# A change to a kernel

A Trainium2 kernel in raw Bass. Each change is traced through the code before it is run; then its result is given, and at the end why.

## The inputs

From the reference program:

~~~python
D_MODEL = 1024
BATCH = 1
SEQ = 1024
DEPTH = 2
ML_HEADS = 4
ML_DK = 64
ML_DV = 128
ML_CHUNK = 64
CONV_K = 4
GLA_HEADS = 4
GLA_DK = 64
GLA_DV = 128
GLA_CHUNK = 64
GLA_LOWRANK = 16
GLA_TAU = 16.0
ML_QK_W = ML_HEADS * ML_DK
ML_V_W = ML_HEADS * ML_DV
GLA_QK_W = GLA_HEADS * GLA_DK
GLA_V_W = GLA_HEADS * GLA_DV
AB_SPLITS = (2 * ML_QK_W, ML_V_W, ML_V_W, ML_HEADS, ML_HEADS, GLA_QK_W, GLA_QK_W, GLA_V_W, GLA_V_W, GLA_LOWRANK)
AB_IN = sum(AB_SPLITS)
AB_OUT = ML_V_W + GLA_V_W
SWA_Q_HEADS = 16
SWA_KV_HEADS = 2
SWA_HEAD_DIM = 64
SWA_GROUP = SWA_Q_HEADS // SWA_KV_HEADS
WINDOW = 128
ROT_DIM = SWA_HEAD_DIM // 4
ROPE_THETA = 500000.0
QKV_W = (SWA_Q_HEADS + 2 * SWA_KV_HEADS) * SWA_HEAD_DIM
N_GROUPS = 4
EXPERTS_PER_GROUP = 8
N_EXPERTS = N_GROUPS * EXPERTS_PER_GROUP
TOP_K = 2
D_FF_EXPERT = 512
MOE_BLOCK = 128
EPS = 1e-6
kernel_name = "hybrid_mlstm_gla_swa_hmoe"
F32 = jnp.float32
~~~

The reference program's inputs, by name, type and shape:

~~~text
x: float32 [1, 1024, 1024]
positions: int32 [1, 1024]
mix_norm: float32 [2, 1024]
ffn_norm: float32 [2, 1024]
final_norm: float32 [1024]
ab_w_in: float32 [1, 1024, 3096]
ab_conv_w: float32 [1, 4, 512]
ab_conv_b: float32 [1, 512]
ml_igate_b: float32 [1, 4]
ml_fgate_b: float32 [1, 4]
ml_head_norm: float32 [1, 512]
gla_w_lr_up: float32 [1, 16, 256]
gla_gate_b: float32 [1, 256]
gla_head_norm: float32 [1, 512]
ab_w_out: float32 [1, 1024, 1024]
swa_w_qkv: float32 [1, 1024, 1280]
swa_b_qkv: float32 [1, 1280]
swa_sinks: float32 [1, 16]
swa_w_o: float32 [1, 1024, 1024]
swa_b_o: float32 [1, 1024]
router_group_w: float32 [2, 1024, 4]
router_group_b: float32 [2, 4]
router_expert_w: float32 [2, 1024, 32]
router_expert_b: float32 [2, 32]
expert_w_gate: float32 [2, 32, 1024, 512]
expert_w_up: float32 [2, 32, 1024, 512]
expert_w_down: float32 [2, 32, 512, 1024]
~~~

## The kernel

This version passes the check below. Parts that the changes do not touch are left out, as marked.

~~~python
from contextlib import ExitStack
import concourse.bass as bass
from concourse import mybir
F32 = mybir.dt.float32
F32R = mybir.dt.float32r
I32 = mybir.dt.int32
U32 = mybir.dt.uint32
ALU = mybir.AluOpType
ACT = mybir.ActivationFunctionType
AX = mybir.AxisListType
ds = bass.ds
P = 128
BANK = 512
# ... lines 14 to 30 left out
class Memory:
# ... lines 32 to 43 left out
    def ps(self, name, shape, dtype=F32):
        return self.ctx.enter_context(self.nc.psum_tensor(f"{self.prefix}_{name}", shape, dtype))
# ... lines 46 to 57 left out
class Routing:
# ... lines 59 to 64 left out
    def scratch(self, x, exact, y):
# ... lines 66 to 68 left out
        self.both, self.before = (exact[:, at:at + 128].rearrange("p (t e) -> p t e", t=4) for at in (768, 896))
# ... lines 70 to 100 left out
        last = v.tensor_scalar(R.before[:, 0], R.hot[:, 0, 0], 0.0, None, ALU.mult)
    else:
        last = v.tensor_tensor(R.before[:, t % 4], R.before[:, (t - 1) % 4].bitcast(F32), R.both[:, (t - 1) % 4].bitcast(F32), ALU.add)
# ... lines 104 to 112 left out
def mark_slots(v, dve, c, R, t):
# ... lines 114 to 118 left out
    v.tensor_tensor(R.level, R.reached[:, :, 0:LEVELS], R.reached[:, :, 1:], ALU.subtract)
# ... lines 120 to 128 left out
        last = v.tensor_scalar(R.slot_hot[:, k], c["iota"][:], R.slot[:, k:k + 1], None, ALU.is_equal)
# ... lines 130 to 135 left out
        last = mm(entered, R.slot_hot[:, k], R.block_hot[:, k].rearrange("p l n -> p (l n)"), start=(k == 0), stop=(k == 1))
# ... lines 137 to 158 left out
def split_tensor(mem, name, shape):
# ... lines 160 to 174 left out
            self.x_rows = [mem.sb(f"x_rows{j}", [P, 1024]) for j in range(2)]
def experts(nc, keeper, c, A, layer, R, logits, weight, u_rows, y_rows, raw, raw_ready, over, after, ahead):
    E, UNITS, RAW, SPLIT = N_EXPERTS, 12, len(raw), 4
    last_pair = E // 2 - 1
    by_partition = lambda name: A[name][layer].rearrange("e (p a k) n -> e a p k n", p=P, a=2)
    w_gate, w_up = by_partition("expert_w_gate"), by_partition("expert_w_up")
    w_down = A["expert_w_down"][layer].rearrange("e (a k p) n -> e a p k n", p=P, a=2)
    with ExitStack() as ctx:
        mem = Memory(nc, ctx, f"exp{layer}", keeper)
        two = lambda name, shape, dt=F32: [mem.sb(f"{name}{j}", shape, dt) for j in range(2)]
        split = [split_tensor(mem, f"w{s}", [P, 2048]) for s in range(SPLIT)]
        x_rows = two("x_rows", [P, 1024])
        x_hi, x_lo = split_tensor(mem, "x", [P, 8, P])
        split = [(ahead.w_hi[u] if u < 2 else hi, lo) for u, (hi, lo) in enumerate(split)]
        x_rows = ahead.x_rows
        weighted, tiles = layer == 1, 8 if layer == 1 else 1
        y = two("y", [P, 1024])
        with ExitStack() as under:
            last_parts = Memory(nc, under, f"exp{layer}l", keeper).sb("last_parts", [P, 1024])
        (last_hi, last_lo), hot = split_tensor(mem, "last", [P, 1024]), mem.sb("hot", [P, 8, P], F32R)
        hid_hi, hid_lo = split_tensor(mem, "hid", [P, 4, P])
        silu, hid = mem.sb("silu", [P, BANK]), mem.sb("hid", [P, BANK])
        rows_u, rows_y = R.rows_u, R.rows_y
        g_top, g_sum, g_shift, top = mem.sb("g_top", [P, 8]), mem.sb("g_sum", [P, 8]), mem.sb("g_shift", [P, 8, 4]), mem.sb("top", [P, 2, 8])
        late, w_last, token, tokens, w_slot = mem.sb("late", [P, 2, 8]), mem.sb("w_last", [P, 8]), mem.sb("token", [P, 1]), mem.sb("tokens", [P, 8]), mem.sb("w_slot", [P, 1])
# ... lines 200 to 206 stand in the diff
        gathered, scattered = ahead.gathered, [mem.sem(f"scattered{j}") for j in range(2)]
        lo_ready = [mem.sem(f"lo_ready{s}") for s in range(SPLIT)]
        unit_done, x_turned_s, x_hi_s, x_cols_s, silu_done, hid_ready, hid_turned_s, hid_hi_s, hid_cols_s, y_copied, y_free = (
            mem.sem(x) for x in ("unit_done", "x_turned", "x_hi", "x_cols", "silu_done", "hid_ready",
                                 "hid_turned", "hid_hi", "hid_cols", "y_copied", "y_free"))
        row_halves = (slice(0, BANK), slice(BANK, 1024))
        by_token_half = lambda x: x.rearrange("p k (h n) -> p h k n", h=2)
        hi_ready = ahead.hi_ready
        number = lambda unit: unit[0] * UNITS + (4 + unit[1])
        raw_slot = lambda unit: (4 + unit[1]) % RAW
        split_slot = lambda unit: (4 + unit[1]) % SPLIT
        loaded_count = lambda unit: (unit[0] * (UNITS // RAW) + (4 + unit[1]) // RAW + 1) * 16
        lo_count = lambda unit: unit[0] * (UNITS // SPLIT) + (4 + unit[1]) // SPLIT + 2
        done_count = lambda unit: number(unit) + 1 + SPLIT
        def sync(sp):
            def load(unit, src):
                s = raw_slot(unit)
                sp.wait_ge(lo_ready[split_slot((0, unit[1] - RAW))], lo_count((unit[0], unit[1] - RAW)))
                dst = raw[s][:].rearrange("p (k n) -> p k n", k=src.shape[1])
                sp.dma_start(dst, src).then_inc(raw_ready[s], 16)
            def gate_of(e, pair, u):
                for half in range(2):
                    load((pair, u + half), w_gate[e, half])
            def up_then_down(e, pair, u):
                for half in range(2):
# ... lines 232 to 278 left out
        def tensor(pe):
            pe.sem_inc(unit_done, SPLIT)
            pe.sem_inc(hid_turned_s, 1)
            def turn(out, rows, k):
                for h in range(2):
                    half = slice(64 * h, 64 * h + 64)
                    last = nc.tensor.transpose(out[:, h, k], rows[half, k * P:(k + 1) * P], c["ident"][half, half])
                return last
            def turn_x(j):
                for k in range(8):
                    last = turn(x_turned, x_rows[j], k)
# ... lines 290 to 293 left out
                w_hi, w_lo = (part[:].rearrange("p (k n) -> p k n", k=K) for part in split[s])
                hi, lo = x_parts
                for k in range(K):
                    for n, out in enumerate(outs):
                        cols = slice(n * BANK, (n + 1) * BANK)
                        for t, (x, w) in enumerate(((hi, w_hi), (hi, w_lo), (lo, w_hi))):
                            if turned_next and k == K - 1 and n == len(outs) - 1 and t == 2:
                                pe.wait_ge(*turned_next)
                            last = nc.tensor.matmul(out, x[:, k0 + k], w[:, k, cols], start=(first and k == 0 and t == 0),
                                                    stop=(last_unit and k == K - 1 and t == 2))
                last.then_inc(unit_done, 1)
            def gate_up(e, unit, rows_next=None):
                pair, u = unit
                pe.wait_ge(x_cols_s, e + 1)
                pe.wait_ge(hid_ready, e + 1)
                for m, out in enumerate((gate_out, up_out)):
                    for half in range(2):
                        multiply((pair, u + 2 * m + half), (x_hi, x_lo), 4 * half, 4, [out[:]], half == 0, half == 1,
                                 rows_next if (m, half) == (1, 1) else None)
            def down_of(e, unit, hid_next=None):
                pair, u = unit
                pe.wait_ge(hid_cols_s, e + 1)
                pe.wait_ge(y_copied, e + 1)
                for half in range(2):
                    multiply((pair, u + half), (hid_hi, hid_lo), 2 * half, 2, [y_out[:, 0:BANK], y_out[:, BANK:]], half == 0, half == 1,
# ... lines 319 to 325 stand in the diff
                pe.wait_ge(diag_made, 1)
                for half in range(2):
                    last = nc.tensor.matmul(y_out[:, half * BANK:(half + 1) * BANK], c["ones"][:],
                                            x_diag[half], start=True, stop=True)
                last.then_inc(spread, 1)
            over.tensor(pe)
            for k in range(24):
                nc.tensor.transpose(first_x_turned[:, k % 4], c["ident"][:], c["ident"][:])
            pe.wait_ge(gathered[0], 16)
            for half in range(2):
                for k in range(4 * half, 4 * half + 4):
                    last = nc.tensor.transpose(first_x_turned[:, k], x_rows[0][:, k * P:(k + 1) * P], c["ident"][:])
                last.then_inc((first_turned, x_turned_s)[half], 1)
            pe.wait_ge(hid_ready, 1)
            for m, out in enumerate((gate_out, up_out)):
                for half in range(2):
                    if m == 0:
                        pe.wait_ge((first_lo, x_cols_s)[half], 1)
                    elif half == 1:
                        turn_x(1)
                    multiply((-1, 8 + 2 * m + half), (x_hi, x_lo), 4 * half, 4, [out[:]], half == 0, half == 1,
                             (gathered[1], 16) if (m, half) == (1, 0) else None)
            pe.wait_ge(hid_ready, 2)
            turn_hid()
            if weighted:
                spread_weights()
            with pe.Fori(0, last_pair) as pair:
                for q in range(2):
                    e = 2 * pair + 1 + q
                    gate_up(e, (pair, 6 * q), (gathered[q], 16 * pair + 32))
                    turn_x(q)
                    down_of(e - 1, (pair, 6 * q + 4), (hid_ready, e + 2))
                    turn_hid()
            gate_up(E - 1, (last_pair, 0))
            down_of(E - 2, (last_pair, 4), (hid_ready, E + 1))
            turn_hid()
            for k in range(14):
                nc.tensor.transpose(first_x_turned[:, k % 4], c["ident"][:], c["ident"][:])
            down_of(E - 1, (last_pair, 6))
        def scalar(act):
            def make_hi(unit):
                act.wait_ge(raw_ready[raw_slot(unit)], loaded_count(unit))
                act.wait_ge(unit_done, number(unit) + 1)
                nc.scalar.activation(split[split_slot(unit)][0][:], raw[raw_slot(unit)][:], ACT.Copy).then_inc(hi_ready, 1)
            def x_high(e):
                act.wait_ge(x_turned_s, e + 1)
                nc.scalar.activation(by_token_half(x_hi[:]), x_turned[:], ACT.Copy).then_inc(x_hi_s, 1)
            def silu_of(e, gate_unit):
                act.wait_ge(unit_done, done_count(gate_unit))
                act.wait_ge(hid_ready, e + 1)
# ... lines 376 to 382 stand in the diff
                nc.scalar.activation(y[j][:], y_out[:], ACT.Copy).then_inc(y_copied, 1)
            over.scalar(act)
            act.wait_ge(shifted, 1)
            nc.scalar.activation(g_shift[:], g_shift[:], ACT.Exp)
            nc.scalar.activation(top[:, 1], top[:, 1], ACT.Exp).then_inc(powered, 1)
            for half, (turned, done) in enumerate(((first_turned, first_hi), (x_turned_s, x_hi_s))):
                act.wait_ge(turned, 1)
                nc.scalar.activation(x_hi[:, 4 * half:4 * half + 4], first_x_turned[:, 4 * half:4 * half + 4], ACT.Copy).then_inc(done, 1)
            for u in range(10, 13):
                make_hi((-1, u))
            silu_of(0, (-1, 9))
            act.wait_ge(unit_done, done_count((-1, 11)))
            x_high(1)
            make_hi((-1, 13))
            hid_high(0)
            make_hi((-1, 14))
            with act.Fori(0, last_pair) as pair:
                for q in range(2):
                    e, u = 2 * pair + 1 + q, 6 * q
                    make_hi((pair, u + 3))
                    make_hi((pair, u + 4))
                    silu_of(e, (pair, u + 1))
                    make_hi((pair, u + 5))
                    make_hi((pair, u + 6))
                    make_hi((pair, u + 7))
# ... lines 408 to 415 left out
                make_hi((last_pair, u))
            copy_y(E - 2, 0, (last_pair, 5))
            hid_high(E - 1)
            after.scalar_early(act)
            act.wait_ge(unit_done, done_count((last_pair, 7)))
            for cols in row_halves:
                nc.scalar.activation(last_hi[:, cols], y_out[:, cols], ACT.Copy, scale=w_slot[:] if weighted else 1.0).then_inc(last_hi_made, 1)
            if not weighted:
                act.wait_ge(last_made, 2)
                copy_y(E - 1, 1, (last_pair, 7))
        def vector(dve):
            for s in range(SPLIT):
                dve.sem_inc(lo_ready[s], 1)
            dve.sem_inc(hid_ready, 1)
            def make_lo(unit):
                dve.wait_ge(hi_ready, number(unit) + 1)
                hi, lo = split[split_slot(unit)]
                nc.vector.tensor_tensor(lo[:], raw[raw_slot(unit)][:], hi[:].bitcast(F32), ALU.subtract).then_inc(lo_ready[split_slot(unit)], 1)
            def x_low(e):
                dve.wait_ge(x_hi_s, e + 1)
                nc.vector.tensor_tensor(by_token_half(x_lo[:]), x_turned[:], by_token_half(x_hi[:].bitcast(F32)), ALU.subtract).then_inc(x_cols_s, 1)
            def silu_times_up(e, up_unit):
                dve.wait_ge(unit_done, done_count(up_unit))
                dve.wait_ge(silu_done, e + 1)
                dve.wait_ge(hid_turned_s, e + 1)
# ... lines 441 to 447 stand in the diff
            v.tensor_tensor(top[:, 1], R.top[:, 1], R.top[:, 0], ALU.subtract)
            dve.drain()
            v.tensor_tensor(g_shift[:], logits[:, :, 0:4], bc(g_top[:], 2, 4), ALU.subtract).then_inc(shifted, 1)
            make_lo((-1, 8))
            make_lo((-1, 9))
            for half, (made, done) in enumerate(((first_hi, first_lo), (x_hi_s, x_cols_s))):
                part = slice(4 * half, 4 * half + 4)
                dve.wait_ge(made, 1)
                v.tensor_tensor(x_lo[:, part], first_x_turned[:, part], x_hi[:, part].bitcast(F32), ALU.subtract).then_inc(done, 1)
            v.memset(y[1][:], 0.0).then_inc(zeroed, 1)
            make_lo((-1, 10))
            make_lo((-1, 11))
            dve.wait_ge(powered, 1)
            v.tensor_reduce(g_sum[:], g_shift[:], AX.X, ALU.add)
            v.tensor_scalar(top[:, 0], top[:, 1], 1.0, None, ALU.add)
            dve.drain()
            v.tensor_tensor(top[:, 0], top[:, 0], g_sum[:], ALU.mult)
            dve.drain()
            v.reciprocal(weight[:, 0], top[:, 0])
            v.tensor_copy(token[:], rows_u[:, E - 1:E])
            dve.drain()
            v.tensor_tensor(weight[:, 1], weight[:, 0], top[:, 1], ALU.mult)
            v.tensor_scalar(tokens[:], c["limits"][:, 0:8], -1.0, token[:], ALU.mult, ALU.add)
            dve.drain()
            v.tensor_tensor(late[:], weight[:], R.late[:], ALU.mult)
            dve.drain()
            v.tensor_tensor(w_last[:], late[:, 0], late[:, 1], ALU.add)
            if weighted:
                dve.drain()
                v.tensor_tensor(last_parts[:].rearrange("p (t n) -> p t n", t=8), bc(c["ident"][:], 1, 8), bc(w_last[:], 2, P), ALU.mult)\
# ... lines 478 to 489 left out
            if weighted:
                dve.wait_ge(spread, 1)
                dve.drain()
                v.tensor_tensor(last_parts[:], hot[:].bitcast(F32).rearrange("p t n -> p (t n)"), y_out[:], ALU.mult).then_inc(y_copied, 1)
# ... lines 494 to 512 left out
            for half, cols in enumerate(row_halves):
                dve.wait_ge(last_hi_made, half + 1)
                if weighted:
                    last = v.scalar_tensor_tensor(last_lo[:, cols], y_out[:, cols], w_slot[:], last_hi[:, cols].bitcast(F32), ALU.mult, ALU.subtract)
                else:
                    last = v.tensor_tensor(last_lo[:, cols], y_out[:, cols], last_hi[:, cols].bitcast(F32), ALU.subtract)
# ... lines 519 to 542 left out
def experts_over(nc, keeper, c, A, layer, R, u_rows, y_rows):
# ... lines 544 to 547 left out
    with ExitStack() as ctx:
        mem = Memory(nc, ctx, f"over{layer}", keeper)
        mem.sb("first", [P, 3 * 2048])
        x_rows, x_cols = mem.sb("x_rows", [P, 1024]), mem.sb("x_cols", [P, 8, P])
        silu, hid, y = mem.sb("silu", [P, BANK]), mem.sb("hid", [P, BANK]), mem.sb("y", [P, 1024])
# ... lines 553 to 556 left out
        x_turned, gate_out, up_out = mem.ps("x_turned", [P, 8, P]), mem.ps("gate_out", [P, BANK]), mem.ps("up_out", [P, BANK])
        hid_turned, y_out = mem.ps("hid_turned", [P, 4, P]), mem.ps("y_out", [P, 1024])
# ... lines 559 to 598 left out
        def tensor(pe):
            pe.sem_inc(s["y_made"], 1)
            def body(b, e):
                pe.wait_ge(s["gathered"], 16 * b + 16)
                for k in range(8):
                    last = nc.tensor.transpose(x_turned[:, k], x_rows[:, k * P:(k + 1) * P], c["ident"][:])
# ... lines 605 to 612 left out
                for k in range(4):
                    last = nc.tensor.transpose(hid_turned[:, k], hid[:, k * P:(k + 1) * P], c["ident"][:])
                last.then_inc(s["hid_turned_"], 1)
                pe.wait_ge(s["hid_cols_"], b + 1)
                for half in range(2):
                    for k in range(4):
                        last = nc.tensor.matmul(y_out[:, half * BANK:(half + 1) * BANK], hid_cols[:, k],
# ... lines 620 to 622 left out
        def scalar(act):
            def body(b, e):
# ... lines 625 to 628 left out
                nc.scalar.activation(y[:], y_out[:], ACT.Copy).then_inc(s["y_copied"], 1)
            each_block(act, body)
        def vector(dve):
            def body(b, e):
# ... lines 633 to 637 left out
                nc.vector.tensor_tensor(hid[:], silu[:], up_out[:], ALU.mult).then_inc(s["hid_"], 1)
                dve.wait_ge(s["hid_turned_"], b + 1)
                nc.vector.tensor_copy(hid_cols[:], hid_turned[:]).then_inc(s["hid_cols_"], 1)
# ... lines 641 to 679 left out
def make_constants(nc, mem, A):
    c = {}
    for name, shape, dt in (
        ("ident", [P, P], F32), ("tri", [P, P], F32), ("tri_strict", [P, P], F32R), ("ones_exact", [P, P], F32R),
# ... lines 684 to 696 left out
    at, row_loads = 0, []
    for name, src, n in params:
        row_loads.append((c["channel_rows"][at:at + n, :], src.rearrange("(k p) -> k p", p=P)))
        c[name] = c["by_channel"][:, at:at + n]
        if name == "ml_gain":
            c["y_gain"] = c["by_channel"][:, at:at + 8]
        at += n
# ... lines 704 to 715 left out
def fill_patterns(nc, c, pool):
    for name, value in (("ident", 0.0), ("eps", EPS), ("ones_exact", 1.0), ("tri", 1.0), ("tri_gla", 1.0 / GLA_TAU),
# ... lines 718 to 723 left out
    for name, (pattern, step), op, fill in (
        ("ident", down, ALU.not_equal, 1.0), ("tri", up, ALU.is_ge, 0.0),
# ... lines 726 to 736 left out
    nc.gpsimd.tensor_tensor(c["tri_strict"][:], c["tri"][:], c["ident"][:], ALU.subtract)
# ... lines 738 to 745 left out
def layer0(nc, c, A, h, row_loads, const_loads, logits, router, gate_rows, u_rows, R, raw_ring, ring_ready, ahead):
    T, SLOTS, RAW, UNITS = 8, 3, 3, 9
    with ExitStack() as ctx:
        ahead.place(nc, 0, None)
        mem = Memory(nc, ctx, "l0")
# ... lines 751 to 787 left out
        grow, shrink, acc = h[:, 3:5], h[:, 5:7], h[:, 7]
# ... lines 789 to 794 left out
        part_of = lambda at, n: prep[:, at:at + T * n].rearrange("p (t n) -> p t n", t=T)
# ... lines 796 to 803 left out
        pairs = [mem.ps(f"pair{j}", [P, 1024]) for j in range(4)]
# ... lines 805 to 846 left out
        with nc.Block() as block:
# ... lines 848 to 917 left out
            def _(pool):
# ... lines 919 to 934 left out
                g.tensor_tensor(small_lo, by_kind, small_hi.bitcast(F32), ALU.subtract).then_inc(s["small_split"], 1)
# ... lines 936 to 940 left out
                g.tensor_tensor(alpha_flat, alpha_flat, z_log, ALU.subtract).then_inc(s["la_made"], 1)
# ... lines 942 to 971 left out
            def _(pe):
                mm = nc.tensor.matmul
                pe.wait_ge(s["filled"], 1)
                def early_turns(n):
                    for k in range(n):
                        nc.tensor.transpose(bank(3)[:, (k % 4) * P:(k % 4 + 1) * P], c["ident"][:], c["ident"][:])
                def turn_x(t):
# ... lines 979 to 982 left out
                    for k in range(8):
                        last = nc.tensor.transpose(x_turned[t % 2][:, k], rows[t % 2][:, k * P:(k + 1) * P], c["ident"][:])
# ... lines 985 to 995 left out
                def group_part(g, k):
# ... lines 997 to 1013 left out
                    at = place(8 * slab + k)
                    for j in range(2):
                        out = bank(2 * (g % 2) + j)
                        for n, (w, u) in enumerate(((unit_hi, u_hi), (unit_hi, u_lo), (unit_lo, u_hi))):
                            if slab < 2:
                                half, m = quarter // 2, 2 * (quarter % 2) + j
                                last = mm(out, w[:, at, m * P:(m + 1) * P], u[:, 4 * half:4 * half + 4, k], start=(k == 0 and n == 0), stop=(k == 7 and n == 2))
                            else:
                                last = mm(out, u[:, 2 * quarter + j, k], w[:, at], start=(k == 0 and n == 0), stop=(k == 7 and n == 2))
# ... lines 1023 to 1026 left out
                def turn_if():
                    pe.wait_ge(s["small_copied"], 4)
                    rows_ = slice(IF_HIGH, IF_LOW + 8)
                    for t in range(T):
                        last = nc.tensor.transpose(if_turned[:, t], small_cols[rows_, span(t)], c["ident"][rows_, rows_])
# ... lines 1032 to 1043 left out
                def spread_r(t):
# ... lines 1045 to 1047 left out
                    for head in range(4):
                        last = nc.tensor.transpose(bank(6 + t % 2)[:, span(head)], bc(r[:, t, head], 1, P), c["ident"][:])
# ... lines 1050 to 1082 left out
                def turn_keys(t):
# ... lines 1084 to 1088 left out
                    for a in range(2):
                        nc.tensor.transpose(C_[:, a * P:(a + 1) * P], qk[:, 2 + a, span(t)], c["ident"][:])
                    for a in range(2):
                        last = nc.tensor.transpose(C_[:, 256 + a * P:256 + (a + 1) * P], k_end[t % 2][:, a], c["ident"][:])
                    last.then_inc(s["k_turned"], 1)
                def turn_prob(t):
                    pe.wait_ge(s["prob_made"], t + 1)
                    pe.wait_ge(s["k_end_copied"], t + 1)
                    for j in range(4):
                        last = nc.tensor.transpose(C_[:, j * P:(j + 1) * P], prob[:, j * P:(j + 1) * P], c["ident"][:])
# ... lines 1099 to 1127 left out
                def ml_intra(t):
# ... lines 1129 to 1131 left out
                    for head in range(4):
                        at = 2 * (head % 2) + head // 2
                        last = mm(AB[:, head * DV:(head + 1) * DV], prob_t[:, at * P:(at + 1) * P], value(t, 0, head * DV, (head + 1) * DV), start=True, stop=True)
                    last.then_inc(s["ml_made"], 1)
                def gla_intra(t):
                    pe.wait_ge(s["s_even_made"], t + 1)
                    for head in range(4):
                        a, half = head // 2, head % 2
                        at = 2 * half + a
                        mm(gla_out[:, half, a], att[:, at * P:(at + 1) * P], value(t, 1, head * DV, (head + 1) * DV),
# ... lines 1142 to 1151 left out
                def turn_out(u, half):
# ... lines 1153 to 1168 left out
                    for k in range(4 * half, 4 * half + 4):
                        last = nc.tensor.transpose(out_bank(u, half)[:, (k % 4) * P:(k % 4 + 1) * P], h[:, u, k * P:(k + 1) * P], c["ident"][:])
# ... lines 1171 to 1191 left out
                def turn_rows(u, half):
# ... lines 1193 to 1202 left out
                    for k in range(4 * half, 4 * half + 4):
                        last = nc.tensor.transpose(row_bank(u, half)[:, (k % 4) * P:(k % 4 + 1) * P], h[:, u, k * P:(k + 1) * P], c["ident"][:])
# ... lines 1205 to 1278 left out
                def idle_turns(n):
                    for k in range(n):
                        nc.tensor.transpose(ODD[:, (k % 4) * P:(k % 4 + 1) * P], c["ident"][:], c["ident"][:])
# ... lines 1282 to 1320 left out
                nc.tensor.transpose(bank(0)[:, 0:60], c["channel_rows"][:], c["ident"][0:60, 0:60]).then_inc(s["by_channel_turned"], 1)
# ... lines 1322 to 1361 left out
            def _(act):
# ... lines 1363 to 1371 left out
                def u_high(t):
                    act.wait_ge(s["turned_u"], t + 1)
                    a.activation(u_hi[:, t], x_turned[t % 2], ACT.Copy).then_inc(s["u_hi_made"], 1)
                def unit_high(i):
# ... lines 1376 to 1383 left out
                    a.activation(unit_hi[:, place(i)], raw[i % RAW][:], ACT.Copy, scale=c["mix_gain0"][:, i % 8:i % 8 + 1]).then_inc(s["unit_hi_made"], 1)
                def copy_small(half):
# ... lines 1386 to 1389 left out
                    for rows_ in (slice(0, LR_LOW + LOWRANK), slice(IF_HIGH, IF_LOW + 8)):
                        a.activation(small_cols[rows_, half * BANK:(half + 1) * BANK], x[rows_], ACT.Copy).then_inc(s["small_copied"], 1)
# ... lines 1392 to 1394 left out
                def silu(m):
                    act.wait_ge(s["summed"], m + 1)
                    a.activation(qk[:, m, 0:1024], acc, ACT.Silu).then_inc(s["activated"], 1)
# ... lines 1398 to 1479 left out
                def copy_k_end(t):
# ... lines 1481 to 1483 left out
                    a.activation(k_end_rows[:], C_[:, 256:512], ACT.Copy).then_inc(s["k_end_copied"], 1)
                def copy_prob(t):
# ... lines 1486 to 1488 left out
                    a.activation(prob_t[:], C_, ACT.Copy).then_inc(s["prob_copied"], 1)
                def w_high(k):
                    act.wait_ge(w_ready[k], 16)
                    a.activation(w_hi[:, k], w_raw[:, k], ACT.Copy, scale=c["y_gain"][:, k:k + 1]).then_inc(s["w_hi_made"], 1)
                def scale_ml(t):
                    act.wait_ge(s["comb_made"], t + 1)
                    for head in range(4):
                        x = value(t, 0, head * DV, (head + 1) * DV)
                        last = a.activation(x, x, ACT.Copy, scale=inv[:, t, head:head + 1], accum_out=mean[:, t, head:head + 1])
                    last.then_inc(s["ml_scaled"], 1)
                    act.drain()
                def copy_gla(t):
                    act.wait_ge(s["gla_made"], t + 1)
                    a.activation(value(t, 1, 0, BANK).rearrange("p (a o d) -> p o a d", a=2, o=2), gla_out, ACT.Copy).then_inc(s["gla_copied"], 1)
# ... lines 1503 to 1513 left out
                def scale_outputs(t):
                    act.wait_ge(s["rstd_made"], t + 1)
                    for mixer in range(2):
                        for head in range(4):
# ... lines 1518 to 1520 left out
                            else:
                                last = a.activation(x, x, ACT.Copy, scale=factor)
                    last.then_inc(s["rows_scaled"], 1)
                def out_high(u, half):
# ... lines 1525 to 1527 left out
                    a.activation(o_hi[:, 4 * half:4 * half + 4], chunks(out_bank(u, half)), ACT.Copy).then_inc(s["o_hi_made"], 1)
# ... lines 1529 to 1533 left out
                def router_cols(u, half):
# ... lines 1535 to 1537 left out
                    a.activation(r_cols[:, 4 * half:4 * half + 4], chunks(row_bank(u, half)), ACT.Copy).then_inc(s["r_cols_made"], 1)
                def scale_last_rows():
# ... lines 1540 to 1542 left out
                    a.activation(rows_b, rows_b, ACT.Copy, scale=scale[:, T - 1:T]).then_inc(s["last_rows_scaled"], 1)
# ... lines 1544 to 1589 left out
                for u in range(2):
                    act.wait_ge(ring_ready[u], 16)
                    a.activation(ahead.w_hi[u][:], raw_ring[u][:], ACT.Copy).then_inc(ahead.hi_ready, 1)
            @block.vector
            def _(dve):
# ... lines 1595 to 1603 left out
                def u_low(t):
                    dve.wait_ge(s["u_hi_made"], t + 1)
                    v.tensor_tensor(u_lo[:, t], x_turned[t % 2], u_hi[:, t].bitcast(F32), ALU.subtract).then_inc(s["u_lo_made"], 1)
                def unit_low(i):
                    dve.wait_ge(s["unit_hi_made"], i + 1)
                    v.scalar_tensor_tensor(unit_lo[:, place(i)], raw[i % RAW][:], c["mix_gain0"][:, i % 8:i % 8 + 1], unit_hi[:, place(i)].bitcast(F32),
                                           ALU.mult, ALU.subtract).then_inc(s["unit_lo_made"], 1)
# ... lines 1611 to 1619 left out
                def convolve(m):
# ... lines 1621 to 1624 left out
                    v.tensor_scalar(acc, qk[:, m, 0:1024], c["conv_w0"][:, m:m + 1], c["conv_b"][:, m:m + 1], ALU.mult, ALU.add)
                    for tap in range(1, CONV_K):
                        dve.drain()
                        last = v.scalar_tensor_tensor(acc, qk[:, m, tap:tap + 1024], c[f"conv_w{tap}"][:, m:m + 1], acc, ALU.mult, ALU.add)
# ... lines 1629 to 1696 left out
                v.scalar_tensor_tensor(logf[:], if_rows[:, :, 4:8], 0.0, lexp[:], ALU.min, ALU.subtract).then_inc(s["logf_made"], 1)
# ... lines 1698 to 1703 left out
                v.tensor_tensor(r[:], if_rows[:, :, 0:4], bcum[:], ALU.subtract).then_inc(s["r_made"], 1)
# ... lines 1705 to 1742 left out
                v.tensor_tensor(s_inter[:], m_prev[:], big_m[:], ALU.subtract)
                dve.drain()
                v.tensor_tensor(k_weight[:], r[:], m_last[:], ALU.subtract)
                v.tensor_tensor(decay[:], m_prev[:], m_last[:], ALU.subtract)
# ... lines 1747 to 1823 left out
                def w_low(k):
                    dve.wait_ge(s["w_hi_made"], k + 1)
                    v.scalar_tensor_tensor(w_lo[:, k], w_raw[:, k], c["y_gain"][:, k:k + 1], w_hi[:, k].bitcast(F32), ALU.mult, ALU.subtract).then_inc(s["w_lo_made"], 1)
                def out_low(u, half):
                    part = slice(4 * half, 4 * half + 4)
                    dve.wait_ge(s["o_hi_made"], 2 * u + half + 1)
                    v.tensor_tensor(o_lo[:, part], chunks(out_bank(u, half)), o_hi[:, part].bitcast(F32), ALU.subtract).then_inc(s["o_lo_made"], 1)
# ... lines 1831 to 1966 left out
def layer1(nc, keeper, before, c, A, h, weight, y_rows, logits, router, u_rows, R, raw_ring, ring_ready, S, ahead):
# ... lines 1968 to 1974 left out
    with ExitStack() as ctx:
# ... lines 1976 to 1978 left out
            first.sb("before", [P, 5 * 2048])
            o_hi, o_lo = split_tensor(first, "o", [P, 8, P])
        mem = Memory(nc, ctx, "l1", keeper)
# ... lines 1982 to 2021 left out
        turned = mem.ps("turned", [P, 8, P])
        wide = [mem.ps(f"wide{j}", [P, 3 * BANK]) for j in range(2)]
        proj = [w[:, 0:2 * BANK] for w in wide]
        k_turn = [w[:, n_qk + n_kv:n_qk + n_kv + P] for w in wide]
        scores, out, product, Q_ = wide[0][:, 0:2 * BANK], wide[0][:, 2 * BANK:], wide[1][:, 0:2 * BANK], wide[1][:, 2 * BANK:]
# ... lines 2027 to 2050 left out
        def w_high(act, u):
            act.wait_ge(w_ready[u], 16)
            before.until_last_unit(act, 4 + u // 2)
            for k in (2 * u, 2 * u + 1):
                last = nc.scalar.activation(w_hi[:, k], w_in_raw[u][:, k % 2], ACT.Copy, scale=c["mix_gain1"][:, k:k + 1])
            last.then_inc(s["w_hi_made"], 1)
        def w_low(dve, u):
            dve.wait_ge(s["w_hi_made"], u + 1)
            before.until_last_unit(dve, 6 + u // 2)
            for k in (2 * u, 2 * u + 1):
                last = nc.vector.scalar_tensor_tensor(w_lo[:, k], w_in_raw[u][:, k % 2], c["mix_gain1"][:, k:k + 1], w_hi[:, k].bitcast(F32), ALU.mult, ALU.subtract)
# ... lines 2062 to 2150 left out
        def gpsimd(pool):
# ... lines 2152 to 2154 left out
            def rotate(t):
# ... lines 2156 to 2165 left out
                g.tensor_tensor(t1, t1, rot1, ALU.subtract)
# ... lines 2167 to 2204 left out
        def tensor(pe):
            def turn_first():
                for half, done, signal in ((0, "half_in", "half_turned"), (1, "combined", "u_turned")):
                    pe.wait_ge(s[done], 1)
                    for k in range(4 * half, 4 * half + 4):
                        last = nc.tensor.transpose(turned[:, k], h[:, 0, k * P:(k + 1) * P], c["ident"][:])
                    last.then_inc(s[signal], 1)
            def turn_u(t):
                pe.wait_ge(s["combined"], t + 1)
                pe.wait_ge(s["f_made"], t)
                for k in range(8):
                    last = nc.tensor.transpose(turned[:, k], h[:, t, k * P:(k + 1) * P], c["ident"][:])
# ... lines 2217 to 2230 left out
            def make_kv(t):
                pe.wait_ge(s["f_made"], t + 1)
                for k in range(8):
                    last = nc.tensor.matmul(wide[t % 2][:, n_q:n_qk + n_kv], u_cols[:, k], w_kv[:, k], start=(k == 0), stop=(k == 7))
# ... lines 2235 to 2264 left out
            def turn_first_queries():
                pe.wait_ge(s["f_made"], T)
                for k in range(8):
                    last = nc.tensor.transpose(turned[:, k], q[:, 0, k * P:(k + 1) * P], c["ident"][:])
                last.then_inc(s["q_turned"], 1)
            def turn_k(t, dst):
# ... lines 2271 to 2273 left out
                nc.tensor.transpose(dst, q[:, t, n_q:n_qk], c["ident"][:]).then_inc(s["k_turned"], 1)
            def score(G):
# ... lines 2276 to 2286 left out
                for i in range(2):
                    for odd in range(2):
                        part = slice(HEAD_DIM * odd, HEAD_DIM * (odd + 1))
                        at = (2 * odd + i) * 2 * P
                        last = nc.tensor.matmul(scores[:, at + blocks[0] * P:at + 2 * P], q_cols[n % 2][part, 2 * g + i], keys[part, g // 2, n + blocks[0]:n + 2],
                                                start=True, stop=True)
                last.then_inc(s["scored"], 1)
            def turn(G):
                n = G // GROUPS
                pe.wait_ge(s["even_normed"], G + 1)
                pe.wait_ge(s["odd_normed"], G + 1)
                if G == 0:
                    pe.wait_ge(s["q_copied"], 1)
                p_of = heads4(masked[G % 3])
                for b in range(0 if n else 1, 2):
                    if b == 0 and G > GROUPS:
                        pe.wait_ge(s["early_copied"], G - GROUPS)
                    if b == 1 and G > 0:
                        pe.wait_ge(s["prob_copied"], G)
                    for i in range(PER):
                        last = nc.tensor.transpose(turned[:, PER * b + i], p_of[:, i, b], c["ident"][:])
                    last.then_inc(s["prob_turned" if b else "early_turned"], 1)
            def weigh(G):
# ... lines 2310 to 2324 left out
                if n < T - 1:
                    pe.wait_ge(s["rotated"], n + 2)
                    for i in range(2):
                        last = nc.tensor.transpose(out[:, OUT + i * P:OUT + (i + 1) * P], q[:, n + 1, (2 * g + i) * P:(2 * g + i + 1) * P],
                                                   c["ident"][:])
# ... lines 2330 to 2346 left out
            def turn_rows(u, half):
# ... lines 2348 to 2360 left out
                for k in range(4 * half, 4 * half + 4):
                    last = nc.tensor.transpose(dst[:, (k % 4) * P:(k % 4 + 1) * P], h[:, u, k * P:(k + 1) * P], c["ident"][:])
# ... lines 2363 to 2386 left out
            def idle_turns(n):
                for k in range(n):
                    nc.tensor.transpose(product[:, BANK + (k % 4) * P:BANK + (k % 4 + 1) * P], c["ident"][:], c["ident"][:])
# ... lines 2390 to 2407 left out
                    if late or g > 1:
                        idle_turns(8)
                if w >= 0 and (g, late) == (1, 0):
                    turn_rows(w, 1)
            def after_attention():
                a, b = T - 2, T - 1
                turn_rows(a, 0)
                project_out(b, 0, 0, 6)
                turn_rows(a, 1)
                rank(a - 1)
                enter(a - 2)
                project_out(b, 0, 6, 8)
                route_product(a)
                project_out(b, 1, 0, 4)
                turn_rows(b, 0)
                project_out(b, 1, 4, 6)
                enter(a - 1)
                project_out(b, 1, 6, 8)
                turn_rows(b, 1)
                rank(a)
                route_product(b, range(4))
                route_product(b, range(4, 8))
                enter(a)
                idle_turns(24)
                rank(b)
                count()
                idle_turns(14)
                enter(b)
                idle_turns(18)
            spare = wide[1][:, 2 * BANK:]
            def early_turns(n):
                for k in range(n):
                    nc.tensor.transpose(spare[:, (k % 4) * P:(k % 4 + 1) * P], c["ident"][:], c["ident"][:])
            early_turns(10)
            last_rows(0)
            early_turns(20)
            turn_first()
            for t in range(T - 1):
                project(t)
            turn_first_queries()
            project_last(0, 3)
            score(0)
            project_last(3, 5)
            turn_k(T - 2, k_turn[0])
            score(1)
            project_last(5, 7)
            for n in range(T):
                for g in range(GROUPS):
                    G = GROUPS * n + g
                    if 1 < G < LAST - 2:
                        score(G + 2)
                    between(n, g, 0)
                    turn(G)
                    if G == 0:
                        project_last(7, 8)
                        score(2)
                        make_kv(T - 1)
                        score(3)
                        weigh(G)
# ... lines 2467 to 2472 left out
        def scalar(act):
# ... lines 2474 to 2479 left out
            def u_high(t):
# ... lines 2481 to 2483 left out
                a.activation(u_hi[t % 2], turned[:], ACT.Copy).then_inc(s["hi_made"], 1)
            def u_copy(t):
# ... lines 2486 to 2488 left out
                a.activation(u_cols, turned[:], ACT.Copy).then_inc(s["f_made"], 1)
            def w_o_high(k):
                act.wait_ge(w_ready[k // 2], 32)
                a.activation(w_hi[:, k], w_raw[:, k], ACT.Copy).then_inc(s["w_hi_made"], 1)
# ... lines 2493 to 2499 left out
            def norm_even(G):
                j, first = G % 3, 0 if G >= GROUPS else P
                act.wait_ge(s["inv_made"], G + 1)
                for i in range(2):
                    span = slice(i * 2 * P + first, (i + 1) * 2 * P)
                    last = a.activation(masked[j][:, span], masked[j][:, span], ACT.Copy, scale=inv[j][:, i:i + 1])
                last.then_inc(s["even_normed"], 1)
            def copy_turned(G):
                if G >= 1:
                    act.wait_ge(s["out_ready"], G)
                for b in range(0 if G >= GROUPS else 1, 2):
# ... lines 2511 to 2515 left out
                    a.activation(prob_t.rearrange("p (k q) -> p k q", q=P)[:, part], turned[:, part], ACT.Copy).then_inc(s["prob_copied" if b else "early_copied"], 1)
            def out_high(G):
# ... lines 2518 to 2521 left out
                a.activation(o_halves[n % 2][0][:, 2 * g:2 * g + 2], out[:, 0:2 * P].rearrange("p (k q) -> p k q", k=2), ACT.Copy).then_inc(s["o_hi_made"], 1)
            def next_queries(G):
# ... lines 2524 to 2526 left out
                a.activation(q_cols[(n + 1) % 2][:, 2 * g:2 * g + 2], out[:, OUT:BANK].rearrange("p (k q) -> p k q", k=2), ACT.Copy).then_inc(s["q_next"], 1)
# ... lines 2528 to 2530 left out
            def router_cols(u, half):
# ... lines 2532 to 2536 left out
                a.activation(r_cols[:, 4 * half:4 * half + 4], four(row_bank(u, half)), ACT.Copy).then_inc(s["r_cols_made"], 1)
            def scale_last_rows():
# ... lines 2539 to 2541 left out
                a.activation(rows_b, rows_b, ACT.Copy, scale=scale[:, T - 1:T]).then_inc(s["last_rows_scaled"], 1)
            w_high(act, 2)
            for half, done, signal in ((0, "half_turned", "half_hi"), (1, "u_turned", "hi_made")):
                part = slice(4 * half, 4 * half + 4)
                act.wait_ge(s[done], 1)
                a.activation(u_hi[0][:, part], turned[:, part], ACT.Copy).then_inc(s[signal], 1)
            w_high(act, 3)
            act.wait_ge(s["kv_ready"], 16)
            for k in range(8):
                last = a.activation(w_kv[:, k], w_kv[:, k], ACT.Copy, scale=c["mix_gain1"][:, k:k + 1])
# ... lines 2552 to 2559 left out
            a.activation(q_cols[0], turned[:], ACT.Copy).then_inc(s["q_copied"], 1)
# ... lines 2561 to 2592 left out
            for u in range(2):
                act.wait_ge(ring_ready[u], 16)
                a.activation(ahead.w_hi[u][:], raw_ring[u][:], ACT.Copy).then_inc(ahead.hi_ready, 1)
        def vector(dve):
# ... lines 2597 to 2620 left out
            def w_o_low(k):
                dve.wait_ge(s["w_hi_made"], k + 5)
                v.tensor_tensor(w_lo[:, k], w_raw[:, k], w_hi[:, k].bitcast(F32), ALU.subtract).then_inc(s["w_split"], 1)
            def first_low():
                dve.wait_ge(s["combined"], 1)
                for half, done, signal in ((0, "half_hi", "half_lo"), (1, "hi_made", "lo_made")):
                    part = slice(4 * half, 4 * half + 4)
                    dve.wait_ge(s[done], 1)
                    v.tensor_tensor(u_lo[0][:, part], turned[:, part], u_hi[0][:, part].bitcast(F32), ALU.subtract).then_inc(s[signal], 1)
            def u_low(t):
                dve.wait_ge(s["hi_made"], t + 1)
                v.tensor_tensor(u_lo[t % 2], turned[:], u_hi[t % 2].bitcast(F32), ALU.subtract).then_inc(s["lo_made"], 1)
            def take_qkv(t):
# ... lines 2634 to 2636 left out
                v.scalar_tensor_tensor(q[:, t], wide[t % 2][:, 0:n_qk], scale[:, t:t + 1], row_a[:, 0:n_qk], ALU.mult, ALU.add).then_inc(s["taken"], 1)
                v.scalar_tensor_tensor(vals[:, t], wide[t % 2][:, n_qk:n_qk + n_kv], scale[:, t:t + 1], row_a[:, n_qk:], ALU.mult, ALU.add)\
# ... lines 2639 to 2672 left out
            def out_low(G):
# ... lines 2674 to 2679 left out
                v.tensor_tensor(lo[:, 2 * g:2 * g + 2], out[:, 0:2 * P].rearrange("p (k q) -> p k q", k=2), hi[:, 2 * g:2 * g + 2].bitcast(F32), ALU.subtract).then_inc(s["o_lo_made"], 1)
# ... lines 2681 to 2827 left out
def finish(nc, keeper, before, c, A, h, weight, y_rows, out, S):
    T, ACC, both = 8, 4, (2, 4, 6)
    with ExitStack() as ctx:
        mem = Memory(nc, ctx, "finish", keeper)
        y = [mem.sb(f"y{j}", [P, 2, 1024]) for j in range(6)]
        diag, gain, junk = mem.sb("diag", [P, T, 2, P]), mem.sb("gain", [P, 1024]), mem.sb("junk", [P, 1024])
        scale, root = mem.sb("scale", [P, T]), mem.sb("root", [P, T])
        mem.sb("pad", [P, 3 * 4096 - 2 * T])
        y += [mem.sb(f"y{j}", [P, 2, 1024]) for j in range(6, T)]
        acc = [mem.ps(f"acc{j}", [P, 1024]) for j in range(ACC)]
        y_ready = [mem.sem(f"y_ready{j}") for j in range(T)]
        diag_made, summed, combined, rooted, gain_ready, made, stored = (
            mem.sem(x) for x in ("diag_made", "summed", "combined", "rooted", "gain_ready", "made", "stored"))
        def sync_early(sp):
            pass
        def sync(sp):
            before.until_last_unit(sp, 4)
            sp.dma_start(gain[:], broadcast_row(A["final_norm"], P)).then_inc(gain_ready, 16)
            before.until_rows_stored(sp)
            for t in range(T):
                if t < 6:
                    before.until_slot_read(sp, t)
                sp.dma_start(y[t][:], y_rows[256 * t:256 * t + 256, :].rearrange("(p k) d -> p k d", k=2)).then_inc(y_ready[t], 16)
            for t in range(T):
                sp.wait_ge(made, t + 1)
                sp.dma_start(out[0, t * P:(t + 1) * P, :], h[:, t]).then_inc(stored, 16)
            sp.wait_ge(stored, 16 * T)
        def gpsimd(pool):
            before.until_last_rows(pool)
        def tensor(pe):
            mm = nc.tensor.matmul
# ... lines 2859 to 2866 stand in the diff
                pe.wait_ge(y_ready[t], 16)
                for k in (0, 1) if t in both else (1,):
                    for b in range(2):
                        cols = slice(b * BANK, (b + 1) * BANK)
                        mm(acc[t % ACC][:, cols], diag[:, t, k], y[t][:, k, cols], start=(k == 0 or t not in both), stop=False)
            def last_rows(t):
                if t == 0:
                    before.until_last_rows(pe)
                before.multiply_last(t, [acc[t % ACC][:, 0:BANK], acc[t % ACC][:, BANK:]], False).then_inc(summed, 1)
            for t in range(T):
                rows(t)
                last_rows(t)
        def scalar_early(act):
            before.until_last_unit(act, 5)
            for t in range(T):
                for k in (0, 1) if t in both else (1,):
                    last = nc.scalar.activation(diag[:, t, k], c["ident"][:], ACT.Copy, scale=weight[:, k, t:t + 1])
            last.then_inc(diag_made, 1)
            nc.scalar.activation(root[:, 0:1], c["eps"][:], ACT.Sqrt)
            act.drain()
        def vector_early(dve):
            pass
        def scalar(act):
            for t in range(T):
                act.wait_ge(combined, t + 1)
                nc.scalar.activation(junk[:], h[:, t], ACT.Square, accum_out=c["sums"][:, t:t + 1])
                act.drain()
                nc.scalar.activation(root[:, t:t + 1], c["sums"][:, t:t + 1], ACT.Sqrt, bias=c["eps"][:], scale=1.0 / 1024).then_inc(rooted, 1)
        def vector(dve):
# ... lines 2896 to 2900 left out
            def combine(t):
                dve.wait_ge(summed, t + 1)
                nc.vector.tensor_tensor(h[:, t], h[:, t], acc[t % ACC][:], ALU.add).then_inc(combined, 1)
# ... lines 2904 to 2925 left out
        mem = Memory(nc, ctx, "base")
# ... lines 2927 to 2964 left out
~~~

## The check

Each version is built for the chip and then run in the instruction-level simulator with its race detector on. The run must end, and the outputs must be finite and agree with the reference within bounds. A version can fail by a data race, a semaphore race, a deadlock, NaN or inf, wrong values, a read of memory that it has not written, or a refusal by the build. The simulator fills memory that was never written with NaN and refuses most reads of bytes that still belong to an earlier tile.

## Change 1, to the kernel above

~~~diff
--- before.py
+++ after.py
@@ -200,7 +200,7 @@
         x_turned = mem.ps("x_turned", [P, 2, 8, 64])
         first_x_turned = x_turned[:].rearrange("p h k n -> p (h k n)").rearrange("p (k n) -> p k n", n=P)
         gate_out, up_out = mem.ps("gate_out", [P, BANK]), mem.ps("up_out", [P, BANK])
-        hid_turned, y_out = mem.ps("hid_turned", [P, 4, P]), mem.ps("y_out", [P, 1024])
+        hid_turned, y_out = mem.ps("hid_turned", [P, 2, 8, 64])[:, :, 0:4], mem.ps("y_out", [P, 1024])
         first_turned, first_hi, first_lo = (mem.sem(x) for x in ("first_turned", "first_hi", "first_lo"))
         zeroed, shifted, powered, diag_made, spread = (mem.sem(x) for x in ("zeroed", "shifted", "powered", "diag_made", "spread"))
         last_hi_made, last_made = mem.sem("last_hi_made"), mem.sem("last_made")
@@ -319,7 +319,7 @@
                              hid_next if half == 1 else None)
             def turn_hid():
                 for k in range(4):
-                    last = nc.tensor.transpose(hid_turned[:, k], hid[:, k * P:(k + 1) * P], c["ident"][:])
+                    last = turn(hid_turned, hid, k)
                 last.then_inc(hid_turned_s, 1)
             x_diag = [last_parts[:, half * BANK:(half + 1) * BANK] for half in range(2)]
             def spread_weights():
@@ -376,7 +376,7 @@
                 nc.scalar.activation(silu[:], gate_out[:], ACT.Silu).then_inc(silu_done, 1)
             def hid_high(e):
                 act.wait_ge(hid_turned_s, e + 2)
-                nc.scalar.activation(hid_hi[:], hid_turned[:], ACT.Copy).then_inc(hid_hi_s, 1)
+                nc.scalar.activation(by_token_half(hid_hi[:]), hid_turned, ACT.Copy).then_inc(hid_hi_s, 1)
             def copy_y(e, j, down_unit):
                 act.wait_ge(unit_done, done_count(down_unit))
                 act.wait_ge(y_free, e + 1)
@@ -441,7 +441,7 @@
                 nc.vector.tensor_tensor(hid[:], silu[:], up_out[:], ALU.mult).then_inc(hid_ready, 1)
             def hid_low(e):
                 dve.wait_ge(hid_hi_s, e + 1)
-                nc.vector.tensor_tensor(hid_lo[:], hid_turned[:], hid_hi[:].bitcast(F32), ALU.subtract).then_inc(hid_cols_s, 1)
+                nc.vector.tensor_tensor(by_token_half(hid_lo[:]), hid_turned, by_token_half(hid_hi[:].bitcast(F32)), ALU.subtract).then_inc(hid_cols_s, 1)
             v = nc.vector
             over.vector(dve)
             v.tensor_reduce(g_top[:], logits[:, :, 0:4], AX.X, ALU.max)
@@ -2859,8 +2859,8 @@
             def rows(t):
                 if t == 0:
                     for k in range(14):
-                        at = BANK + (k % 4) * P
-                        nc.tensor.transpose(acc[3][:, at:at + P], c["ident"][:], c["ident"][:])
+                        at = (k % 4) * P
+                        nc.tensor.transpose(acc[2][:, at:at + P], c["ident"][:], c["ident"][:])
                     pe.wait_ge(diag_made, 1)
                 if t >= ACC:
                     pe.wait_ge(combined, t - ACC + 1)
~~~

### Trace

1. Hunks in order.
 - Hunk 1: `hid_turned` becomes `[P, 2, 8, 64]` sliced `[:, :, 0:4]`. Its PSUM tile grows from 2 KiB to 4 KiB, and `y_out` behind it moves up.
 - Hunk 2: `turn_hid` calls `turn(hid_turned, hid, k)`, two 64-row transposes per k.
 - Hunks 3 and 4: `hid_high` and `hid_low` use the `by_token_half` view.
 - Hunk 5: in `finish`, 14 filler transposes move from the second half of `acc[3]` to the first half of `acc[2]`.

2. PSUM map of `experts`, allocated in order.
 - Before: `x_turned` 0-1, `gate_out` 2, `up_out` 3, `hid_turned` 4, `y_out` 5-6. Bank 7 was unused.
 - After: `hid_turned` 4-5, `y_out` 6-7. That is 8 × 2 KiB = 16 KiB, exactly full. Layer 0's `pairs` (4 × 2 banks) and `finish`'s `acc` (4 × 2) also take all eight, so no lasting PSUM tile can be in the way. It fits.

3. Are the new transposes legal? For k=0, h=1: `rows[64:128, 0:128]` with `c["ident"][64:128, 64:128]` gives [128, 64] into `out[:, 1, 0]`. The two halves are different row tiles, and the Trainium skill's PSUM page reports a collision when different row tiles write one bank × quadrant. With 8 × 64 fp32 = 2 KiB per h, h=0 lands in bank 4 and h=1 in bank 5, so they do not meet.

4. Do the shapes and columns agree? `hid_hi` `[P, 4, P]` under "p k (h n) -> p h k n" with h=2 is [P, 2, 4, 64], equal to `hid_turned`. Element (h, k, n) is token 64h+n of chunk k, so the values land as before. Every column that is read is written: k runs 0..3, and columns 4..7 are sliced off. Hunks 2 to 4 hold.

5. Is `hid_turned` overwritten too early?
 - At expert e, `down_of(e - 1, ...)` first waits `hid_cols_s` ≥ e, so `hid_low(e - 1)` has read it before `turn_hid` writes again. The last trip, E-1, has the same shape.
 - Bank 5 belonged to `experts_over`'s `y_out`. The first `turn_hid` waits `hid_ready` 2, which comes from the vector engine after `over.vector` and after `silu_done`, incremented by the scalar engine behind `over.scalar` with its `y_out` copy. That closes it.

6. Hunk 5: `acc[2]` first half is bank 4, now `hid_turned`. PE passed `hid_cols_s` ≥ E in `down_of(E - 1, (last_pair, 6))`, so its readers are done. The former target, `acc[3]` second half, is bank 7, now `y_out`; moving away from it was needed. Real writes to banks 6-7 start at `rows(3)`, after `last_rows(0)` runs `before.until_last_rows(pe)` and multiplies with the last parts made from `y_out`. `finish` is consistent.

7. Who else follows an `experts` call and relied on bank 7 being idle? Layer 0's experts are followed by `layer1`. Its PSUM tiles are `turned` (2 banks, 0-1), `wide[0]` (3, 2-4) and `wide[1]` (3, 5-7). `spare = wide[1][:, 2 * BANK:]` is therefore bank 7. The tensor body begins `early_turns(10)`, writing `spare[:, (k % 4) * P:...]` with no wait; then come `last_rows(0)` and `early_turns(20)`.

8. Follow the layer-0 tail, with `weighted` False.
 - PE ends with `down_of(E - 1, (last_pair, 6))`, whose final matmul increments `unit_done`. PE then goes straight to `early_turns(10)`, transposing `ident` into all 512 columns of bank 7.
 - At the same `unit_done`, the scalar engine starts `last_hi[:, cols]` from `y_out[:, cols]`: half 0 is bank 6, half 1 is bank 7. The vector engine then reads both halves for `last_lo`, and `copy_y(E - 1, 1, (last_pair, 7))` reads all of `y_out`.
 - Does anything make PE wait for those reads? No wait stands among the printed lines between the last `down_of` and the first transpose. The waits on `y_copied` were for earlier experts. Before the change `y_out` ended at bank 6, so `spare` touched nothing live.

9. The calling code in lines 2927 to 2964 is left out, so a barrier there is unseen. However, the `before.until_...` handshakes and the filler's deliberate choice of the idle bank fit engines running straight on.

10. Weighing: views, shapes, row tiles, space and `finish` hold. The fault is `early_turns(10)` of `layer1` writing bank 7 while the scalar and vector engines still read `y_out` there. It is unordered on every schedule, and ten short transposes would start as the reads begin. Identity values could also corrupt the last expert's rows, but the race should be met first. Forecast: a data race on PSUM bank 7 at the boundary from layer 0's experts to layer 1.

Verdict before the run: it fails with a data race (chance of passing: 8 in 100).

### Result

The version read memory that it had not written, or went out of bounds.

~~~text
RuntimeError: Attempt to read data for psum tensor exp0_y_out (id: 14) accessed memory that's potentially conflicting with
  - l1_wide1 (line 45, 
~~~

## Trying a fix

Steps 7 and 8 found it: the message's `exp0_y_out` is the reader's tile, now banks 6-7, and `l1_wide1`, banks 5-7, owns the overlapping `spare`. The text is cut after "line 45". Bank 4 is free once `down_of(E - 1, ...)` passes its `hid_cols_s` wait.

~~~diff
--- before.py
+++ after.py
@@ -2435,5 +2435,5 @@
                 enter(b)
                 idle_turns(18)
-            spare = wide[1][:, 2 * BANK:]
+            spare = wide[0][:, 2 * BANK:]
             def early_turns(n):
                 for k in range(n):
~~~

Both `early_turns` calls now write bank 4, where `hid_high` and `hid_low` of the last expert have finished before the last `down_of` matmuls. `wide[0]` otherwise covers only `gate_out` and `up_out`, whose readers are also done. No space or count changes. The remaining risk is the left-out body of `last_rows(0)`: its result likely takes a two-bank pair such as `wide[0][:, 0:2 * BANK]`, not bank 4, but that is unseen. Chance of passing: 86 in 100.

The patched version passed the check.

The patched version passed: with `spare` on bank 4 the refused read is gone, and nothing else in the change failed the check; it was not run on a chip. The patch cures the fault, adds no wait and keeps every line of the change and all the filler transposes. The forecast guessed at the left-out body of `last_rows(0)`; the pass shows no conflict there but does not show which banks it uses.

## Why change 1 failed

The rule comes from the check: most reads are refused where another tile has taken the bytes. Which read tripped is not named; it is likely `last_hi`, `last_lo` or `copy_y(E - 1, 1, (last_pair, 7))`. Before the change, only bank 7's idleness protected these lines.

A chip could be harmed: nothing holds the transposes back, so they can overwrite results not yet read, and the Trainium skill's PSUM page says a TensorE write meeting another engine's read in one bank and quadrant raises an error and gives wrong data.

The trace in hindsight. Steps 7 and 8 reached the right bytes, writer and readers. Step 10 went wrong in the class: "the race should be met first". It weighed the race only against corrupted values and never considered the simulator's check on which tile owns the bytes.

The printed check says the simulator "refuses most reads of bytes that still belong to an earlier tile". The two tensors named in steps 7 and 8 are different tiles on one bank, which was enough to put a refused read beside the data race in the forecast.

The message also settles what step 9 left open: a barrier in the unseen calling lines that held the transposes behind the reads of `y_out` would have kept `l1_wide1` off those bytes in this run too. Step 6 holds: the filler in `finish` was moved off the new `y_out`. The trace named no second fault, and the patched version showed none.

To carry over. When a PSUM tile grows and pushes its neighbours up, recheck against the new banks every later write, fillers included, that no wait orders after the readers of the moved tiles. If the late reader and the early writer use different tensors on the same bytes, expect this simulator's ownership check as well as its race detector.
